# A change to a kernel

A Trainium2 kernel in raw Bass. Each change is traced through the code before it is run; then its result is given, and at the end why.

## The inputs

From the reference program:

~~~python
D_MODEL = 1024
BATCH = 1
SEQ = 512
DEPTH = 2
DEC_BATCH = 1
DEC_SEQ = 32
PAST_LEN = 512
CHUNK = 64
QBLK = 128
EPS = 1e-6
MLA_HEADS = 8
NOPE_DIM = 64
ROPE_DIM = 32
V_DIM = 64
Q_LORA = 384
KV_LORA = 256
ROPE_THETA = 10000.0
MLA_SCALE = (NOPE_DIM + ROPE_DIM) ** -0.5
DSA_HEADS = 8
DSA_KV_HEADS = 2
DSA_GROUP = DSA_HEADS // DSA_KV_HEADS
DSA_HEAD_DIM = 64
DSA_SCALE = DSA_HEAD_DIM ** -0.5
IDX_HEADS = 8
IDX_DIM = 64
IDX_W_SCALE = (IDX_HEADS ** -0.5) * (IDX_DIM ** -0.5)
TOPK_MAX = 256
NUM_BUCKETS = 32
MAX_DISTANCE = 128
W_A = MLA_HEADS * V_DIM
W_B = DSA_HEADS * DSA_HEAD_DIM
SPLIT_SIZES = (Q_LORA, KV_LORA, ROPE_DIM, W_A,
               W_B, DSA_KV_HEADS * DSA_HEAD_DIM, DSA_KV_HEADS * DSA_HEAD_DIM,
               IDX_HEADS * IDX_DIM, IDX_DIM, IDX_HEADS, W_B,
               D_MODEL, D_MODEL)
IN_WIDTH = sum(SPLIT_SIZES)
kernel_name = "hybrid_mla_dsa_streaming_step"
_drawn_inputs = setup_inputs
def setup_inputs(seed: int = 0) -> dict:
    key = jax.random.key(seed)
    ks = jax.random.split(key, 24)
    nrm = jax.random.normal
    f32 = jnp.float32
    H = MLA_HEADS
    return {
        "x_prompt": nrm(ks[0], (BATCH, SEQ, D_MODEL), f32),
        "x_sample": nrm(ks[1], (DEC_BATCH, DEC_SEQ, D_MODEL), f32),
        "c_prompt": nrm(ks[2], (BATCH, D_MODEL), f32),
        "c_sample": nrm(ks[3], (DEC_BATCH, D_MODEL), f32),
        "cache_ckv": nrm(ks[4], (DEPTH, DEC_BATCH, PAST_LEN, KV_LORA), f32),
        "cache_krope": nrm(ks[5], (DEPTH, DEC_BATCH, PAST_LEN, ROPE_DIM), f32),
        "cache_kb": nrm(ks[6], (DEPTH, DEC_BATCH, PAST_LEN, DSA_KV_HEADS, DSA_HEAD_DIM), f32),
        "cache_vb": nrm(ks[7], (DEPTH, DEC_BATCH, PAST_LEN, DSA_KV_HEADS, DSA_HEAD_DIM), f32),
        "cache_kidx": nrm(ks[8], (DEPTH, DEC_BATCH, PAST_LEN, IDX_DIM), f32),
        "w_ada": nrm(ks[9], (DEPTH, D_MODEL, 3 * D_MODEL), f32) * (0.5 * D_MODEL ** -0.5),
        "b_ada": nrm(ks[10], (DEPTH, 3 * D_MODEL), f32) * 0.01,
        "g_norm": 1.0 + 0.02 * nrm(ks[11], (DEPTH, D_MODEL), f32),
        "w_in": nrm(ks[12], (DEPTH, D_MODEL, IN_WIDTH), f32) * D_MODEL ** -0.5,
        "g_qnorm": 1.0 + 0.02 * nrm(ks[13], (DEPTH, Q_LORA), f32),
        "w_uq": nrm(ks[14], (DEPTH, Q_LORA, H * (NOPE_DIM + ROPE_DIM)), f32) * Q_LORA ** -0.5,
        "g_kvnorm": 1.0 + 0.02 * nrm(ks[15], (DEPTH, KV_LORA), f32),
        "w_ukv": nrm(ks[16], (DEPTH, KV_LORA, H * (NOPE_DIM + V_DIM)), f32) * KV_LORA ** -0.5,
        "w_oa": nrm(ks[17], (DEPTH, W_A, D_MODEL), f32) * W_A ** -0.5,
        "w_ob": nrm(ks[18], (DEPTH, W_B, D_MODEL), f32) * W_B ** -0.5,
        "w_out": nrm(ks[19], (DEPTH, D_MODEL, D_MODEL), f32) * D_MODEL ** -0.5,
        "rel_bias": nrm(ks[20], (NUM_BUCKETS, DSA_HEADS), f32) * 0.5,
        "g_final": 1.0 + 0.02 * nrm(ks[21], (D_MODEL,), f32),
    }
def setup_inputs(seed=0):
    import zlib
    import numpy as np
    out = dict(_drawn_inputs(seed))
    spreads = {}
    factors = {'cache_ckv': 5.827,
     'cache_krope': 8.0,
     'cache_kb': 3.404,
     'cache_vb': 2.799,
     'cache_kidx': 3.151,
     'b_ada': 4.138,
     'g_norm': 2.914,
     'g_qnorm': 8.0,
     'w_uq': 3.434,
     'g_kvnorm': 2.855,
     'rel_bias': 5.596,
     'g_final': 2.743}
    for name, (base, spread) in spreads.items():
        noise = np.random.default_rng([zlib.crc32(name.encode()), seed]).standard_normal(out[name].shape)
        drawn = base * np.exp(spread * noise) if base else spread * noise
        out[name] = __import__('jax').numpy.asarray(drawn.astype(out[name].dtype))
    for name, factor in factors.items():
        out[name] = (out[name] * factor).astype(out[name].dtype)
    return out
~~~

## The kernel

This version passes the check below. Parts that the changes do not touch are left out, as marked.

~~~python
from contextlib import ExitStack
import numpy as np
import concourse.bass as bass
from concourse import mybir
from concourse.alu_op_type import AluOpType as ALU
F32 = mybir.dt.float32
BF16 = mybir.dt.bfloat16
F32R = mybir.dt.float32r
ACT = mybir.ActivationFunctionType
AX = mybir.AxisListType
P = 128
D = 1024
TP, TS = 512, 32
NT = TP + TS
HF = NT // 2
PAST = 512
DEPTH = 2
KD = D // P
NH = 8
NOPE, ROPE, VD = 64, 32, 64
QL, KVL = 384, 256
# ... lines 22 to 33 left out
NQ = TP // P
DOFF, ND = 543, 672
EARLY_GB = 2
FIRST_DSA = 2 + NH * NQ
# ... lines 38 to 48 stand in the diff
    t += [("ukt", n, 64, 1024) for n in range(2)]
# ... lines 50 to 62 stand in the diff
def fill_places():
    places, jobs = {}, fillers()
    dense = len(jobs) - 32
    for i, j in enumerate(jobs):
        places.setdefault(FIRST_DSA + i - dense if i >= dense else i * (FIRST_DSA - 2) // (dense - 1), []).append(j)
    return places
def fillers():
    f = [("gb", t, b) for t in range(EARLY_GB, 4) for b in range(2)]
    f += [("qb", t, b) for t in range(4) for b in range(2)] + [("kb", 0, b) for b in range(2)]
    f += [("ma", t, b) for t in range(8) for b in range(2)]
# ... lines 73 to 79 stand in the diff
    j += [("uk", t, 0) for t in range(4)] + [("uv", t, 0) for t in range(4)]
    j += [("uqr", r, b) for r in range(2) for b in range(2)]
    j += [("uqn", t, b) for t in range(4) for b in range(2)]
    j += fillers()
    for f in range(8):
# ... lines 85 to 90 stand in the diff
    s = [("ms", m, 0) for m in range(2)]
    s += [("mp", h, i) for h in range(NH) for i in range(NQ)]
# ... lines 93 to 100 left out
def half(b):
    return slice(b * HF, (b + 1) * HF)
def build(nc, A):
# ... lines 104 to 107 left out
    job_no = {j: i for i, j in enumerate(jobs)}
    steps = attention_steps()
    NS = len(steps)
    splits = [(k, n) for k, n, _, _ in tiles if k in SPLIT]
    split_no = {tile: i for i, tile in enumerate(splits)}
    fill_at = fill_places()
    off, offs = 0, {}
    for k, n, p, w in stored_tiles():
        offs[k, n] = off
        off += p * w
    with ExitStack() as ctx:
        def sb(name, shape, dt=F32):
            return ctx.enter_context(nc.sbuf_tensor(name, shape, dt))
        def sem(name):
            return ctx.enter_context(nc.semaphore(name))
        h_hi = sb("h_hi", [P, KD, NT], F32R)
        h_lo = sb("h_lo", [P, KD, NT], F32R)
        w_hi = sb("w_hi", [P, 2, SLOT], F32R)
        w_lo = sb("w_lo", [P, 2, SLOT], F32R)
# ... lines 127 to 130 left out
        gate_a = sb("gate_a", [P, 4, NT])
        gate_b = sb("gate_b", [P, 4, NT])
# ... lines 133 to 141 left out
        qi = wide[:, 4352:4352 + 4 * NT].rearrange("p (a t) -> p a t", a=4)
# ... lines 143 to 148 left out
        th_b = wide[:, 4352:8704].rearrange("p (a t) -> p a t", a=8)
        qb = sb("qb", [P, 4, NT])
        kb = sb("kb", [P, NT])
        vb = sb("vb", [P, NQ, P])
        wi = sb("wi", [P, 5, NH])
        ckv = sb("ckv", [P, 2, NT])
# ... lines 155 to 165 left out
        probs = sb("probs", [P, 3, NT])
        cq = probs
        pT = sb("pT", [P, 2, 5 * P])
        rstd = [pT[:, n, 0:NT] for n in range(2)]
        logit = sb("logit", [P, 2, NT])
# ... lines 171 to 176 left out
        ring = sb("ring", [P, RING, SLOT])
# ... lines 178 to 200 left out
        ps = ctx.enter_context(nc.psum_tensor("ps", [P, 2, 512], F32))
# ... lines 202 to 204 left out
        def w(kind, n):
            return ring[:, slot_of[kind, n], :]
# ... lines 207 to 213 stand in the diff
            for g in range(2):
                last = dve.scalar_tensor_tensor(out=mod[:, 0:16, g], in0=mod[:, 0:16, g], scalar=0.5,
# ... lines 216 to 230 left out
        s_xout = sem("x_in_dram")
        s_four = sem("four_ada_tiles_used")
# ... lines 233 to 239 stand in the diff
        s_st = sem("first_summed")
        s_rt = sem("first_root")
        s_pre = sem("prelude_vector")
        ada_pair = [buf.rearrange("p a t -> p (a t)")[:, o:o + 2 * D].rearrange("p (a k) -> p a k", a=2)
                    for buf, o in ((bias_p, 0), (bias_p, 2 * D), (gate_a, 0), (qb, 0), (ring, 0))]
        ada_pair += [wide[:, o:o + 2 * D].rearrange("p (a k) -> p a k", a=2) for o in (4352, 4352 + 2 * D, 4352 + 4 * D)]
        pool_tiles = (2, 4, 7, 9, 12)
# ... lines 247 to 252 stand in the diff
            repeat_f = pT[0:TS, 1, 3 * P:4 * P]
            @block.sync
            def _(sp):
                sp.dma_start(silu_c[:, :, :], bass.AP(tensor=A["c"].tensor, offset=0, ap=[[0, P], [D, 2], [1, D]])
                             ).then_inc(s_c, 16)
                for dst, src in ((relb[:, :], A["relb"]), (onehot, A["onehot"])):
                    sp.dma_start(dst, src).then_inc(s_bias_in, 16)
                for g in range(8):
# ... lines 261 to 263 left out
                    if g == 1:
                        for dst, src in ((ones[:, :], A["ones"]), (xT, A["xT"])):
                            sp.dma_start(dst, src).then_inc(s_x, 16)
                o = offs["kx", 0]
                sp.dma_start(ring[:, 2, :], A["wts"][DEPTH - 1, o:o + P * SLOT].rearrange("(p w) -> p w", p=P)
                             ).then_inc(s_kx0, 16)
                for dst, src in ((b_ada[:, :], A["b_ada"][DEPTH - 1]), (g_x[:, :], A["g_x"][DEPTH - 1]),
                                 (masks_f, A["masks"]), (repeat_f, A["repeat"]),
                                 (ident[:, :], A["ident"]), (swap[:, :], A["swap"]), (rope_cos[:, :], A["cos"]), (rope_sin[:, :], A["sin"]),
                                 (g_fin[:, :], A["g_fin"])):
                    sp.dma_start(dst, src).then_inc(s_const, 16)
                sp.dma_start(x_dram, A["xT"]).then_inc(s_xout, 16)
# ... lines 276 to 281 stand in the diff
                    tensor=scratch.tensor, offset=DOFF - 384 - (P - 1), ap=[[1, P], [ND, NH], [1, TP]])).then_inc(s_btab, 16)
                for r in range(4):
                    sp.dma_start(bias_s[TS * r:TS * r + TS, :, :], bass.AP(
# ... lines 285 to 287 left out
            def _(pe):
# ... lines 289 to 300 left out
            def _(act):
# ... lines 302 to 305 left out
                act.activation(tmp[0:NH, :, :].rearrange("p a t -> p (a t)")[:, 0:ND].rearrange("p (b n) -> p b n", b=2),
                               turned[0:NH, :, 0:ND // 2], ACT.Copy).then_inc(s_bsb, 1)
# ... lines 308 to 324 left out
                act.wait_ge(s_st, KD)
                act.wait_ge(s_pre, 1)
# ... lines 327 to 334 stand in the diff
                pool.wait_ge(s_brow, 1)
                for n, t in enumerate(pool_tiles):
                    pool.wait_ge(s_first[t // 2], 16)
                    for g in range(2):
                        if 2 * n + g >= 4:
# ... lines 340 to 347 stand in the diff
                def link(ins):
                    chain[0] += 1
# ... lines 350 to 357 left out
                for t in range(16):
# ... lines 359 to 367 left out
                    if t == 3:
                        dve.sem_inc(s_four, 1)
# ... lines 370 to 374 left out
        s_w = [sem(f"weights_loaded{r}") for r in range(RING)]
        s_par = sem("layer_vectors_loaded")
        s_cache = sem("cache_loaded")
        s_whi = sem("weights_hi_ready")
        s_wlo = sem("weights_lo_ready")
        s_hs = sem("h_shifted")
        s_hhi = sem("h_hi_ready")
        s_hp = sem("h_lo_odd")
        s_he = sem("h_lo_even")
        s_raw = sem("raw_keys_copied")
        s_swp = sem("rotary_key_swapped")
        s_wtn = sem("index_weights_turned")
# ... lines 387 to 392 stand in the diff
        s_ada = sem("ada_tile_done")
        s_xsq = sem("x_squared")
        s_xsum = sem("x_squares_added")
# ... lines 396 to 401 stand in the diff
        s_kx = sem("index_keys_ready")
        s_kxc = sem("key_copies_ready")
# ... lines 404 to 434 left out
        s_oev = sem("output_bank_read")
# ... lines 436 to 439 left out
        s_vch = sem("vector_chain")
# ... lines 441 to 447 stand in the diff
        nums = [s.num for s in looped]
        assert max(nums) - min(nums) + 1 == len(nums)
        isteps = [(i, h) for i in (1, 2, 3, 4) for h in range(NH)]
        def index_banks(n):
            return (ps, turned)[n % 2]
# ... lines 453 to 470 left out
        for j, i in job_no.items():
            k, t, _ = j
# ... lines 473 to 480 left out
        added = {job: n + 1 for n, job in enumerate(j for j in last_order() if j[0])}
        with nc.Fori(0, DEPTH) as layer:
            with nc.Block() as block:
                @block.sync
                def _(sp):
# ... lines 486 to 492 stand in the diff
                                sp.dma_start(xT[:, 4 * g:4 * g + 4, :], x_dram[:, 4 * g:4 * g + 4, :]).then_inc(s_xld[g], 16)
                        if n >= RING:
                            sp.wait_ge(*used_up[tiles[n - RING][0:2]])
                        o = offs[kind, t]
                        sp.dma_start(ring[0:p, n % RING, 0:width],
                                     A["wts"][layer, o:o + p * width].rearrange("(p w) -> p w", p=p)
                                     ).then_inc(s_w[n % RING], 16)
                        if n == 4:
                            sp.wait_ge(s_xin, KD)
                            for dst, src in ((ck_s[:, :, 0:PAST], A["ckT"]), (cv_s[:, 0:4, :], A["ckv"]),
# ... lines 503 to 505 left out
                                sp.dma_start(dst, src[layer]).then_inc(s_cache, 16)
                    sp.wait_ge(s_lno, 1)
                    sp.dma_start(A["o_ckv"][layer], ckv[:, :, :]).then_inc(s_out, 16)
                    sp.wait_ge(s_kx, 2)
                    sp.dma_start(A["o_kr"][layer], kr[64:96, :]).then_inc(s_out, 16)
                    sp.wait_ge(s_vb, 2)
                    sp.dma_start(A["o_vbp"][layer], vb[:, :, :]).then_inc(s_out, 16)
                    sp.dma_start(A["o_vbs"][layer], vb_s[0:TS, 4, :]).then_inc(s_out, 16)
                    sp.wait_ge(s_qkb, 10)
                    sp.dma_start(A["o_kb"][layer], kb[:, :]).then_inc(s_out, 16)
                    sp.wait_ge(s_out, 16 * 14)
                @block.tensor
                def _(pe):
                    def loaded(kind, n):
                        pe.wait_ge(s_w[slot_of[kind, n]], 16 * load_no[kind, n])
                    def bank(job):
                        i = job_no[job]
# ... lines 523 to 533 stand in the diff
                    def project(job):
                        kind, t, b = job
                        pe.wait_ge(s_wlo, split_no[kind, t] + 1)
                        out = bank(job)
# ... lines 538 to 554 stand in the diff
                            for b in range(2):
                                last = pe.matmul(turned[0:ROPE, b, 0:HF], swap[64:96, 64:96], raw_kw[64:96, half(b)],
                                                 start=True, stop=True)
                            last.then_inc(s_swp, 1)
# ... lines 559 to 562 left out
                            last.then_inc(s_wtn, 1)
                    for b in range(2):
                        project(("vb", 0, b))
                    pe.wait_ge(s_kx, 2)
                    for n, (i, h) in enumerate(isteps):
                        if h % 2 == 0 and i == 1:
                            pe.wait_ge(s_iq, 2 * (h // 2) + 2)
# ... lines 570 to 724 left out
                    def values(s):
# ... lines 726 to 749 left out
                        if s == 1:
                            pe.wait_ge(s_oev, 1)
# ... lines 752 to 758 left out
                    for s in range(NS + 3):
                        if s < NS:
                            scores(s)
                        if 0 <= s - 2 < NS:
                            turn(s - 2)
                        if s - 3 >= 0:
# ... lines 765 to 781 stand in the diff
                @block.scalar
                def _(act):
# ... lines 784 to 788 left out
                    def full(job):
                        i = job_no[job]
                        act.wait_ge(s_full, i + 1)
                        return pj[i % 3]
                    def free(ins, job):
                        ins.then_inc(s_free[job_no[job] % 3], 1)
# ... lines 795 to 797 left out
                    def gate(job):
# ... lines 799 to 804 left out
                        act.activation(tmp[:, n % 2, HF:NT], src, ACT.Copy).then_inc(s_gin, 1)
                        act.wait_ge(s_gin, 2 * n + 2)
                        act.sem_inc(s_free[job_no[job] % 3], 1)
                    prepared = [0]
# ... lines 809 to 820 stand in the diff
                            if k >= 5:
                                act.wait_ge(s_hp, (k - 3) // 2)
                            dst = squares[:, k // 2 % 2, :]
                        else:
                            dst = h_hi[:, k, :]
                        act.activation(dst[:, 0:TP], tmp[:, k % 2, 0:TP], ACT.Identity, bias=mod[:, k, 0:1])
                        last = act.activation(dst[:, TP:NT], tmp[:, k % 2, TP:NT], ACT.Identity, bias=mod[:, k, 1:2])
                        if k % 2:
                            last.then_inc(s_hs, 1)
# ... lines 830 to 844 stand in the diff
                            for n in range(5):
                                m = P if n < 4 else TS
                                last = act.activation(wi[0:m, n, :], po[0:m, NH * n:NH * n + NH], ACT.Copy, scale=IDX_SCALE)
                            last.then_inc(s_wi, 1)
                    act.wait_ge(s_kx, 2)
                    act.dma_start(A["o_ki"][layer], ki[0:64, :]).then_inc(s_out, 16)
                    for b in range(2):
                        job = ("vb", 0, b)
                        act.activation(raw_v[:, half(b)], full(job)[:, 0:HF], ACT.Copy).then_inc(s_vbf, 1)
                        act.wait_ge(s_vbf, b + 1)
                        act.sem_inc(s_free[job_no[job] % 3], 1)
# ... lines 856 to 965 left out
                    def project_out(job):
# ... lines 967 to 988 left out
                        act.sem_inc(s_free[job_no[job] % 3], 1)
                    for s in range(NS + 2):
                        if s < NS:
# ... lines 992 to 1003 stand in the diff
                        act.wait_ge(s_xup, n + 1)
                        if f >= 3:
                            act.wait_ge(s_xsum, added[f - 2, b])
                        act.activation(squares[:, f % 2 if f else 2, half(b)], xT[:, f, half(b)],
                                       ACT.Square).then_inc(s_xsq, 1)
                        if b:
                            act.dma_start(x_dram[:, f, :], xT[:, f, :]).then_inc(s_out, 16)
                        if (f, b) in ((6, 1), (7, 1)):
                            act.wait_ge(s_xst, f - 5)
                            act.activation(rstd[0][:, half(f - 6)], ps[:, f - 6, 0:HF], ACT.Sqrt,
                                           bias=eps[:, :], scale=1.0 / D).then_inc(s_xrt, 1)
                @block.vector
                def _(dve):
                    chain = [0]
                    def link(ins):
# ... lines 1019 to 1021 left out
                    def full(job):
                        i = job_no[job]
                        dve.wait_ge(s_full, i + 1)
                        return pj[i % 3]
                    def free(ins, job):
                        ins.then_inc(s_free[job_no[job] % 3], 1)
                    def h_rest(k):
                        dve.wait_ge(s_hhi, k + 1)
# ... lines 1030 to 1033 left out
                        last.then_inc(s_he, 1)
                        dve.wait_ge(s_he, k // 2 + 1)
                    for k in range(KD):
                        if k % 2 and k >= 3:
                            dve.wait_ge(s_hs, (k - 1) // 2)
# ... lines 1039 to 1175 left out
                    def adaptive(n, g):
                        if g == 0:
                            dve.wait_ge(s_w[slot_of["ada", n]], 16 * load_no["ada", n])
                        dve.tensor_tensor_reduce(unread, w("ada", n)[:, 0:D], silu_c[:, g, :],
                                                 1.0, 0.0, ALU.mult, ALU.add, mod[:, n, g:g + 1]).then_inc(s_ada, 1)
                        dve.wait_ge(s_ada, 2 * n + g + 1)
# ... lines 1182 to 1195 left out
                    for g in range(2):
                        last = dve.scalar_tensor_tensor(out=mod[:, 16:24, g], in0=mod[:, 16:24, g], scalar=0.5,
# ... lines 1198 to 1203 stand in the diff
                            ja, jb = ("ya", f, b), ("yb", f, b)
                            free(dve.scalar_tensor_tensor(out=probs[:, 0, 0:HF], in0=th_a[:, f, half(b)], scalar=1.0,
                                                          in1=full(ja)[:, 0:HF], op0=ALU.add, op1=ALU.mult), ja)
                            link(dve.scalar_tensor_tensor(out=probs[:, 1, 0:HF], in0=th_b[:, f, half(b)], scalar=1.0,
# ... lines 1208 to 1218 stand in the diff
                            dve.wait_ge(s_xsq, n + 1)
                            acc = squares[:, 2, half(b)]
                            dve.tensor_tensor(acc, acc, squares[:, f % 2, half(b)], ALU.add).then_inc(s_xsum, 1)
                            dve.wait_ge(s_xsum, added[f, b])
                    for n, (f, b) in enumerate(last_order()):
                        dve.wait_ge(s_xld[f // 4], 16)
# ... lines 1225 to 1236 left out
                        dve.sem_inc(s_free[job_no[job] % 3], 1)
# ... lines 1238 to 1244 left out
                    for b in range(2):
                        dve.wait_ge(s_xrt, b + 1)
# ... lines 1247 to 1249 left out
                def _(pool):
                    split = [0]
                    def rest(count=1):
                        for _ in range(count):
# ... lines 1254 to 1265 stand in the diff
                    rest(2)
                    pool.wait_ge(s_wlo, 3)
                    pool.wait_ge(s_cache, 16 * 7)
                    pool.wait_ge(s_kx, 2)
                    pool.tensor_copy(ki_s[0:64, TP:NT], ki[0:64, TP:NT])
                    pool.tensor_copy(ki_s[64:128, TP:NT], ki[64:128, TP:NT])
                    pool.tensor_copy(kr_s[64:96, TP:NT], kr[64:96, TP:NT]).then_inc(s_kxc, 1)
                    pool.wait_ge(s_kxc, 1)
                    rest(4)
# ... lines 1275 to 1293 left out
                    pool.tensor_copy(ck_s[:, :, TP:NT], ckv[:, :, TP:NT]).then_inc(s_gch, 1)
# ... lines 1295 to 1299 left out
                    for t in range(EARLY_GB, 4):
                        for b in range(2):
                            gate(gate_b, t, b)
                        rest()
                    rest(5)
                    pool.wait_ge(s_qkb, 10)
# ... lines 1306 to 1316 stand in the diff
        f_out = sem("final_stored")
        with nc.Block() as block:
            @block.vector
            def _(dve):
                for k in range(KD):
# ... lines 1322 to 1324 left out
            def _(sp):
                for k in range(KD):
                    sp.wait_ge(f_y, k + 1)
                    sp.dma_start(A["o_y"][:, k, :], (gate_a, gate_b)[k // 4][:, k % 4, :]).then_inc(f_out, 16)
                sp.wait_ge(f_out, 16 * KD)
# ... lines 1330 to 1354 left out
def _tile(wm, cols):
    wm = wm[:, cols]
    return wm.reshape(-1, P, wm.shape[1]).transpose(1, 0, 2)
def _weights(l, w_ada, w_in, w_uq, w_ukv, w_oa, w_ob, w_out):
    r = np.arange
    pair = lambda base, t: np.concatenate([base + 64 * t + r(64), base + 64 * (t + 4) + r(64)])
    span = lambda base, t: base + P * t + r(P)
# ... lines 1362 to 1366 left out
             "vb": _tile(w_in[l], O_VB + r(P)),
             "kb": _tile(w_in[l], O_KB + r(P))}
    spans = {"qi": O_QI, "ga": O_GA, "ckv": O_CKV, "cq": O_CQ, "ma": O_MA, "mb": O_MB}
    parts = []
    for kind, t, p, width in stored_tiles():
        if kind == "ada":
# ... lines 1373 to 1378 stand in the diff
        elif kind in spans:
            a = _tile(w_in[l], span(spans[kind], t))
        elif kind in ("gb", "qb"):
            a = _tile(w_in[l], pair(O_GB if kind == "gb" else O_QB, t))
# ... lines 1383 to 1397 left out
def kernel(x_prompt, x_sample, c_prompt, c_sample, cache_ckv, cache_krope, cache_kb, cache_vb, cache_kidx,
# ... lines 1399 to 1402 left out
     g_norm, w_in, g_qnorm, w_uq, g_kvnorm, w_ukv, w_oa, w_ob, w_out, rel_bias, g_final) = (
# ... lines 1404 to 1411 left out
    ins.update(
# ... lines 1413 to 1415 left out
        wts=np.stack([_weights(l, w_ada, w_in, w_uq, w_ukv, w_oa, w_ob, w_out) for l in range(DEPTH)]),
        ckT=cache_ckv[:, 0].reshape(DEPTH, PAST, 2, P).transpose(0, 3, 2, 1),
        ckv=cache_ckv[:, 0].reshape(DEPTH, 4, P, KVL).transpose(0, 2, 1, 3),
        krT=cache_krope[:, 0].transpose(0, 2, 1),
        kbT=cache_kb[:, 0].reshape(DEPTH, PAST, P).transpose(0, 2, 1),
        vb=cache_vb[:, 0].reshape(DEPTH, 4, P, P).transpose(0, 2, 1, 3),
        kiT=cache_kidx[:, 0].transpose(0, 2, 1))
    outs = {"o_ckv": [DEPTH, P, 2, NT], "o_kr": [DEPTH, ROPE, NT], "o_vbp": [DEPTH, P, NQ, P], "o_vbs": [DEPTH, TS, P],
# ... lines 1424 to 1426 left out
    arrays, A = {}, {}
    for name, a in ins.items():
        arrays[f"in_{name}"] = a = np.ascontiguousarray(a)
        A[name] = nc.dram_tensor(f"in_{name}", a.shape, mybir.dt.from_np(a.dtype), kind="ExternalInput").ap()
    for name, shape in outs.items():
        A[name] = nc.dram_tensor(f"out_{name}", shape, F32, kind="ExternalOutput").ap()
# ... lines 1433 to 1447 left out
~~~

## The check

Each version is built for the chip and then run in the instruction-level simulator with its race detector on. The run must end, and the outputs must be finite and agree with the reference within bounds. A version can fail by a data race, a semaphore race, a deadlock, NaN or inf, wrong values, a read of memory that it has not written, or a refusal by the build. The simulator fills memory that was never written with NaN and refuses most reads of bytes that still belong to an earlier tile.

## Change 1, to the kernel above

~~~diff
--- before.py
+++ after.py
@@ -38,11 +38,11 @@
 ADA_STEP = 6
 RING = 3
 SLOT = 1024
-SPLIT = ("kx", "qi", "vb", "ga", "ckv", "cq", "gb", "qb", "kb", "ma", "mb", "wx")
+SPLIT = ("kx", "qi", "vb", "ga", "ckv", "cq", "gb", "qb", "kb", "ma", "mb", "wo", "wx")
 O_CQ, O_CKV, O_KR, O_GA, O_QB, O_KB, O_VB, O_QI, O_KI, O_WI, O_GB, O_MA, O_MB = (
     0, 384, 640, 672, 1184, 1696, 1824, 1952, 2464, 2528, 2536, 3048, 4072)
 def weight_tiles():
-    t = [("qi", n, P, 1024) for n in range(4)] + [("vb", 0, P, 1024)]
+    t = [("qi", n, P, 1024) for n in range(1, 4)] + [("vb", 0, P, 1024)]
     t += [("ga", n, P, 1024) for n in range(4)] + [("ckv", n, P, 1024) for n in range(2)]
     t += [("cq", n, P, 1024) for n in range(3)] + [("gb", n, P, 1024) for n in range(4)]
     t += [("uk", 0, P, 1024), ("uv", 0, P, 1024)] + [("uq", n, P, 768) for n in range(3)]
@@ -50,13 +50,13 @@
     second = {(k, n): s for s, jobs in fill_places().items() for k, n, b in jobs if b}
     used = [tile for tile in second]
     need = {("uvs", 0): 3}
-    for tile, before in zip(used[2:] + [("wx", 0), ("wx", 1)], used):
+    for tile, before in zip(used[2:] + [("wo", 0), ("wo", 1)], used):
         need[tile] = second[before] + 1
     for n in range(24):
         need["ada", n] = ADA_STEP + 2 * n
     t += [(k, n, P, 1024) for k, n in sorted(need, key=need.get)]
-    t += [("wo", n, P, 1024) for n in range(8)] + [("wx", n, P, 1024) for n in range(2, 8)]
-    t += [("kx", 0, P, 1024)]
+    t += [("wo", n, P, 1024) for n in range(2, 8)] + [("wx", n, P, 1024) for n in range(8)]
+    t += [("kx", 0, P, 1024), ("qi", 0, P, 1024)]
     return t
 def stored_tiles():
     return sorted(weight_tiles(), key=lambda tile: tile[0] != "ada")
@@ -73,7 +73,7 @@
     f += [("mb", t, b) for t in range(8) for b in range(2)]
     return f
 def bank_jobs():
-    j = [("kx", 0, b) for b in range(2)] + [("qi", t, b) for t in range(4) for b in range(2)]
+    j = [("kx", 0, 0), ("kx", 0, 1), ("qi", 0, 0)] + [("qi", t, b) for t in range(1, 4) for b in range(2)]
     j += [("vb", 0, b) for b in range(2)]
     for k, n in (("ga", 4), ("ckv", 2), ("cq", 3), ("gb", EARLY_GB)):
         j += [(k, t, b) for t in range(n) for b in range(2)]
@@ -85,6 +85,8 @@
         j += [(k, f, b) for b in range(2) for k in ("ya", "yb")]
     j += [("wx", f, b) for f, b in last_order()]
     return j
+def last_job(tile):
+    return ("yb" if tile[0] == "wo" else tile[0], tile[1], 1)
 def last_order():
     return [(f, b) for f in range(6) for b in range(2)] + [(6, 0), (7, 0), (6, 1), (7, 1)]
 def attention_steps():
@@ -207,7 +209,7 @@
         def w8(kind, n):
             return w(kind, n)[:, 0:1024].rearrange("p (k c) -> p k c", k=8)
         def part_of(part, tile):
-            return part[:, (split_no[tile] + 1) % 2, :].rearrange("p (k c) -> p k c", k=8)
+            return part[:, split_no[tile] % 2, :].rearrange("p (k c) -> p k c", k=8)
         x_dram = nc.dram_tensor("x_between", [P, KD, NT], F32, kind="Internal").ap()
         scratch = nc.dram_tensor("bias_rows", [NH, ND], F32, kind="Internal").ap()
         def modulation(dve, link):
@@ -233,7 +235,8 @@
         s_tanh = sem("c_tanh")
         s_silu = sem("c_silu")
         s_kx0 = sem("first_kx_loaded")
-        s_kx0h = sem("first_kx_hi_ready")
+        s_qi0 = sem("first_qi_loaded")
+        s_first_hi = sem("first_tiles_hi_ready")
         s_prod = sem("ada_products")
         s_sum = sem("ada_sums")
         s_sq = sem("first_squared")
@@ -247,6 +250,7 @@
         summed = ck_s.rearrange("p a t -> p (a t)")[:, 0:D]
         th = gate_b.rearrange("p a t -> p (a t)")[:, 0:2 * D].rearrange("p (a k) -> p a k", a=2)
         prod = [th[:, 0, :], th[:, 1, :]] + [buf.rearrange("p a t -> p (a t)")[:, 0:D] for buf in (probs, ckv)]
+        first_raw = ((ring[:, 2, :], s_kx0), (logit.rearrange("p a t -> p (a t)")[:, 0:SLOT], s_qi0))
         with nc.Block() as block:
             onehot = probs[0:NBK, 0:2, :].rearrange("p a t -> p (a t)")[:, 0:ND]
             masks_f = pT[:, 1, 0:3 * P].rearrange("p (a c) -> p a c", a=3)
@@ -276,6 +280,9 @@
                 sp.wait_ge(s_bsb, 1)
                 sp.dma_start(scratch, tmp[0:NH, :, :].rearrange("p a t -> p (a t)")[:, 0:ND]).then_inc(s_bout, 16)
                 sp.wait_ge(s_bout, 16)
+                o = offs["qi", 0]
+                sp.dma_start(first_raw[1][0], A["wts"][DEPTH - 1, o:o + P * SLOT].rearrange("(p w) -> p w", p=P)
+                             ).then_inc(s_qi0, 16)
                 sp.wait_ge(s_four, 1)
                 sp.wait_ge(s_prod, 2)
                 sp.dma_start(bias_p[:, :, :], bass.AP(
@@ -327,8 +334,9 @@
                 act.activation(rstd[0].rearrange("p (b t) -> p b t", b=2), ps[:, :, 0:HF], ACT.Sqrt,
                                bias=eps[:, :], scale=1.0 / D).then_inc(s_rt, 1)
                 sums(2 * len(pool_tiles) - summed_up[0])
-                act.wait_ge(s_kx0, 16)
-                act.activation(w_hi[:, 0, :], ring[:, 2, :], ACT.Copy).then_inc(s_kx0h, 1)
+                for n, (raw, loaded) in enumerate(first_raw):
+                    act.wait_ge(loaded, 16)
+                    act.activation(w_hi[:, n, :], raw, ACT.Copy).then_inc(s_first_hi, 1)
             @block.gpsimd
             def _(pool):
                 pool.wait_ge(s_silu, 2)
@@ -340,8 +348,9 @@
                             pool.wait_ge(s_sum, 2 * n + g - 3)
                         pool.tensor_tensor(prod[(2 * n + g) % 4], ada_pair[t // 2][:, t % 2, :], silu_c[:, g, :],
                                            ALU.mult).then_inc(s_prod, 1)
-                pool.wait_ge(s_kx0h, 1)
-                pool.tensor_tensor(w_lo[:, 0, :], ring[:, 2, :], w_hi[:, 0, :].bitcast(F32), ALU.subtract)
+                for n, (raw, _) in enumerate(first_raw):
+                    pool.wait_ge(s_first_hi, n + 1)
+                    pool.tensor_tensor(w_lo[:, n, :], raw, w_hi[:, n, :].bitcast(F32), ALU.subtract)
             @block.vector
             def _(dve):
                 chain = [0]
@@ -387,6 +396,10 @@
         s_vb = sem("v_ready")
         s_vbf = sem("v_copied")
         s_vtn = sem("v_turned")
+        s_gahi = sem("output_a_hi_ready")
+        s_galo = sem("output_a_lo_ready")
+        s_gbhi = sem("output_b_hi_ready")
+        s_gblo = sem("output_b_lo_ready")
         s_mhi = sem("merged_hi_ready")
         s_mlo = sem("merged_lo_ready")
         s_xld = [sem(f"x_loaded_back{g}") for g in range(2)]
@@ -396,6 +409,7 @@
         s_xst = sem("x_squares_summed")
         s_xrt = sem("x_root_taken")
         s_xin = sem("x_scaled")
+        s_q01 = sem("second_half_of_qi0")
         s_full = sem("bank_full")
         s_free = [sem(f"bank_free{b}") for b in range(3)]
         s_iq = sem("index_queries_ready")
@@ -441,7 +455,7 @@
         s_ach = sem("scalar_chain")
         s_gch = sem("pool_chain")
         s_out = sem("outputs_stored")
-        looped = [*s_w, s_whi, s_wlo, s_hs, s_hhi, s_hp, s_he, s_raw, s_swp, s_wtn, s_vb, s_vbf, s_vtn, s_mhi, s_mlo, *s_xld, s_par, s_cache, s_ada, s_xsq, s_xsum, s_xst, s_xrt, s_xin, s_full, *s_free, s_iq, s_kx, s_kxc,
+        looped = [*s_w, s_whi, s_wlo, s_hs, s_hhi, s_hp, s_he, s_raw, s_swp, s_wtn, s_vb, s_vbf, s_vtn, s_gahi, s_galo, s_gbhi, s_gblo, s_mhi, s_mlo, *s_xld, s_par, s_cache, s_ada, s_xsq, s_xsum, s_xst, s_xrt, s_xin, s_q01, s_full, *s_free, s_iq, s_kx, s_kxc,
                   s_kr8, s_wi, s_isc, s_irl, s_iac, s_sel, s_gin, s_gad, s_gat, s_lat, s_lsq, s_lst, s_lrt, s_lno, s_ctr,
                   s_ctc, s_kv, s_qn, s_qrw, s_qsw, s_qr, s_qap, s_qac, s_sco, s_max, s_exp, s_pro, s_ptt, s_ptc, s_pv, s_oat,
                   s_oev, s_qkb, s_mth, s_m, s_xup, s_vch, s_ach, s_gch, s_out]
@@ -486,7 +500,7 @@
                     for dst, src in ((b_ada, A["b_ada"]), (g_x, A["g_x"]), (g_q, A["g_q"]), (g_kv, A["g_kv"])):
                         sp.dma_start(dst[:, :], src[layer]).then_inc(s_par, 16)
                     for n, (kind, t, p, width) in enumerate(tiles):
-                        if (kind, t) == ("wx", 5):
+                        if (kind, t) == ("wx", 3):
                             sp.wait_ge(s_xout, 16)
                             for g in range(2):
                                 sp.wait_ge(s_m, 8 * g + 8)
@@ -523,11 +537,11 @@
                         if i >= 3:
                             pe.wait_ge(s_free[i % 3], i // 3)
                         return pj[i % 3]
-                    def three(out, tile, k, b):
+                    def three(out, tile, k, b, first=0, stop=KD - 1):
                         hi, lo = part_of(w_hi, tile)[:, k, :], part_of(w_lo, tile)[:, k, :]
-                        pe.matmul(out, hi, h_hi[:, k, half(b)], start=(k == 0), stop=False)
+                        pe.matmul(out, hi, h_hi[:, k, half(b)], start=(k == first), stop=False)
                         pe.matmul(out, lo, h_hi[:, k, half(b)], start=False, stop=False)
-                        return pe.matmul(out, hi, h_lo[:, k, half(b)], start=False, stop=(k == KD - 1))
+                        return pe.matmul(out, hi, h_lo[:, k, half(b)], start=False, stop=(k == stop))
                     def new_squares(b):
                         pe.wait_ge(s_xsum, added[7, b])
                         pe.matmul(ps[:, b, 0:HF], ones[:, :], squares[:, 2, half(b)], start=True, stop=True).then_inc(s_xst, 1)
@@ -538,17 +552,22 @@
                         for k in range(KD):
                             if job == ("wx", 7, 1) and k == KD // 2:
                                 new_squares(0)
+                            if job == ("wx", 0, 0):
+                                pe.wait_ge(s_mlo, k + 1)
+                            elif job == ("wx", 0, 1):
+                                pe.wait_ge(s_mlo, KD + k + 1)
                             last = three(out[:, 0:HF], (kind, t), k, b)
                         last.then_inc(s_full, 1)
-                    outs = [bank(("kx", 0, b)) for b in range(2)]
+                    outs = [(("kx", 0), b, bank(("kx", 0, b))) for b in range(2)]
+                    outs += [(("qi", 0), 0, bank(("qi", 0, 0))), (("qi", 0), 1, ps[:, 0, :])]
                     for k in range(KD):
                         pe.wait_ge(s_hp if k % 2 else s_he, k // 2 + 1)
-                        for b in range(2):
-                            last = three(outs[b][:, 0:HF], ("kx", 0), k, b)
+                        for n, (tile, b, out) in enumerate(outs):
+                            last = three(out[:, 0:HF], tile, k, b)
                             if k == KD - 1:
-                                last.then_inc(s_full, 1)
+                                last.then_inc(s_full if n < 3 else s_q01, 1)
                     for t in range(4):
-                        for b in range(2):
+                        for b in range(2 if t else 0):
                             project(("qi", t, b))
                         if t == 0:
                             pe.wait_ge(s_raw, 2)
@@ -765,17 +784,16 @@
                             values(s - 3)
                         for job in fill_at.get(s, ()):
                             project(job)
-                    pe.wait_ge(s_oev, 3 + 2 * NH)
                     for f in range(8):
-                        loaded("wo", f)
-                        for b in range(2):
-                            for a, (kind, src) in enumerate((("ya", gate_a), ("yb", gate_b))):
+                        pe.wait_ge(s_wlo, split_no["wo", f] + 1)
+                        for b in range(2):
+                            for a, kind in enumerate(("ya", "yb")):
                                 out = bank((kind, f, b))
-                                for k in range(4):
-                                    last = pe.matmul(out[:, 0:HF], w8("wo", f)[:, 4 * a + k, :], src[:, k, half(b)],
-                                                     start=(k == 0), stop=(k == 3))
+                                if f == 0:
+                                    pe.wait_ge(s_galo if a == 0 else s_gblo, 4 if a == 0 else 4 * b + 4)
+                                for k in range(4 * a, 4 * a + 4):
+                                    last = three(out[:, 0:HF], ("wo", f), k, b, 4 * a, 4 * a + 3)
                                 last.then_inc(s_full, 1)
-                    pe.wait_ge(s_mlo, 16)
                     for f, b in last_order():
                         project(("wx", f, b))
                     new_squares(1)
@@ -809,12 +827,13 @@
                     def prepare():
                         n = prepared[0]
                         prepared[0] += 1
-                        if n >= 1:
-                            before = splits[n - 2] if n >= 2 else ("kx", 0)
-                            act.wait_ge(s_full, job_no[(*before, 1)] + 1)
+                        if n == 1:
+                            act.wait_ge(s_q01, 1)
+                        else:
+                            act.wait_ge(s_full, job_no[last_job(splits[n - 2] if n else ("kx", 0))] + 1)
                         tile = splits[n]
                         act.wait_ge(s_w[slot_of[tile]], 16 * load_no[tile])
-                        act.activation(w_hi[:, (n + 1) % 2, :], w(*tile), ACT.Copy).then_inc(s_whi, 1)
+                        act.activation(w_hi[:, n % 2, :], w(*tile), ACT.Copy).then_inc(s_whi, 1)
                     for k in range(KD):
                         act.wait_ge(s_xin, k + 1)
                         if k % 2:
@@ -830,15 +849,17 @@
                             act.wait_ge(s_hs, (k + 1) // 2)
                             last = act.activation(h_hi[:, k, :], dst, ACT.Copy)
                         last.then_inc(s_hhi, 1)
-                        if k == 3:
-                            prepare()
                     prepare()
                     for t in range(4):
                         for b in range(2):
                             job = ("qi", t, b)
-                            act.activation(qi[:, t, half(b)], full(job)[:, 0:HF], ACT.Copy).then_inc(s_iq, 1)
+                            if (t, b) == (0, 1):
+                                act.wait_ge(s_q01, 1)
+                            src = ps[:, 0, :] if (t, b) == (0, 1) else full(job)
+                            act.activation(qi[:, t, half(b)], src[:, 0:HF], ACT.Copy).then_inc(s_iq, 1)
                             act.wait_ge(s_iq, 2 * t + b + 1)
-                            act.sem_inc(s_free[job_no[job] % 3], 1)
+                            if (t, b) != (0, 1):
+                                act.sem_inc(s_free[job_no[job] % 3], 1)
                         prepare()
                         if t == 1:
                             act.wait_ge(s_wtn, 1)
@@ -992,12 +1013,24 @@
                             exp(s)
                         if s >= 2:
                             turn_out(s - 2)
+                        if s == NS:
+                            act.wait_ge(s_oev, 2 + NH)
+                            for t in range(4):
+                                act.activation(h_hi[:, t, :], gate_a[:, t, :], ACT.Copy).then_inc(s_gahi, 1)
                         for job in fill_at.get(s - 1, ()):
                             filler(job)
-                    for f in range(8):
-                        for b in range(2):
+                    for b in range(2):
+                        act.wait_ge(s_oev, (2 if b == 0 else 3) + 2 * NH)
+                        for t in range(4):
+                            act.activation(h_hi[:, 4 + t, half(b)], gate_b[:, t, half(b)], ACT.Copy).then_inc(s_gbhi, 1)
+                    for f in range(6):
+                        prepare()
+                    prepare()
+                    prepare()
+                    for b in range(2):
+                        for f in range(8):
                             act.wait_ge(s_m, 2 * f + b + 1)
-                            act.activation(h_hi[:, f, half(b)], probs[:, 2, half(b)], ACT.Copy).then_inc(s_mhi, 1)
+                            act.activation(h_hi[:, f, half(b)], th_b[:, f, half(b)], ACT.Copy).then_inc(s_mhi, 1)
                     for n, (f, b) in enumerate(last_order()):
                         if b == 0 and prepared[0] < len(splits):
                             prepare()
@@ -1198,6 +1231,11 @@
                                                         in1=b_ada[:, 16:24], op0=ALU.mult, op1=ALU.add)
                     link(last)
                     link(dve.tensor_scalar(mod[:, 16:24, :], mod[:, 16:24, :], 0.5, None, ALU.mult))
+                    for b in range(2):
+                        for t in range(4):
+                            dve.wait_ge(s_gbhi, 4 * b + t + 1)
+                            dve.tensor_tensor(h_lo[:, 4 + t, half(b)], gate_b[:, t, half(b)],
+                                              h_hi[:, 4 + t, half(b)].bitcast(F32), ALU.subtract).then_inc(s_gblo, 1)
                     dve.wait_ge(s_mth, 32)
                     for f in range(8):
                         for b in range(2):
@@ -1208,11 +1246,14 @@
                                                           in1=full(jb)[:, 0:HF], op0=ALU.add, op1=ALU.mult))
                             dve.sem_inc(s_free[job_no[jb] % 3], 1)
                             dve.wait_ge(s_free[job_no[ja] % 3], job_no[ja] // 3 + 1)
-                            if f:
-                                dve.wait_ge(s_mlo, 2 * f + b - 1)
-                            dve.tensor_tensor(probs[:, 2, half(b)], probs[:, 0, 0:HF], probs[:, 1, 0:HF],
+                            dve.tensor_tensor(th_b[:, f, half(b)], probs[:, 0, 0:HF], probs[:, 1, 0:HF],
                                               ALU.add).then_inc(s_m, 1)
                             dve.wait_ge(s_m, 2 * f + b + 1)
+                    for b in range(2):
+                        for f in range(8):
+                            dve.wait_ge(s_mhi, 8 * b + f + 1)
+                            dve.tensor_tensor(h_lo[:, f, half(b)], th_b[:, f, half(b)], h_hi[:, f, half(b)].bitcast(F32),
+                                              ALU.subtract).then_inc(s_mlo, 1)
                     def add_squares(n):
                         f, b = last_order()[n]
                         if f:
@@ -1254,12 +1295,10 @@
                             n = split[0]
                             split[0] += 1
                             pool.wait_ge(s_whi, n + 1)
-                            slot = (n + 1) % 2
+                            slot = n % 2
                             pool.tensor_tensor(w_lo[:, slot, :], w(*splits[n]), w_hi[:, slot, :].bitcast(F32),
                                                ALU.subtract).then_inc(s_wlo, 1)
                     for k in range(1, KD, 2):
-                        if k == 5:
-                            rest()
                         pool.wait_ge(s_hhi, k + 1)
                         last = pool.tensor_tensor(h_lo[:, k, :], squares[:, k // 2 % 2, :], h_hi[:, k, :].bitcast(F32),
                                                   ALU.subtract).then_inc(s_hp, 1)
@@ -1306,11 +1345,10 @@
                     pool.tensor_copy(kb_s[:, TP:NT], kb[:, TP:NT]).then_inc(s_gch, 1)
                     pool.tensor_copy(qb_s[:, :].rearrange("p (a q) -> p a q", a=4), qb[:, :, TP:NT]).then_inc(s_gch, 1)
                     rest(16)
-                    for f in range(8):
-                        for b in range(2):
-                            pool.wait_ge(s_mhi, 2 * f + b + 1)
-                            pool.tensor_tensor(h_lo[:, f, half(b)], probs[:, 2, half(b)], h_hi[:, f, half(b)].bitcast(F32),
-                                               ALU.subtract).then_inc(s_mlo, 1)
+                    for t in range(4):
+                        pool.wait_ge(s_gahi, t + 1)
+                        pool.tensor_tensor(h_lo[:, t, :], gate_a[:, t, :], h_hi[:, t, :].bitcast(F32),
+                                           ALU.subtract).then_inc(s_galo, 1)
                     rest(len(splits) - split[0])
             nc.all_engine_barrier(sems_to_clear=range(min(nums), max(nums) + 1))
         f_y = sem("final_ready")
@@ -1373,6 +1411,8 @@
             a = w_ada[(l + 1) % DEPTH if t < 16 else l][:, span(0, t)].T
         elif kind in whole:
             a = whole[kind]
+        elif (kind, t) == ("qi", 0):
+            a = _tile(w_in[(l + 1) % DEPTH], span(O_QI, 0))
         elif kind == "kx":
             a = np.concatenate([_tile(w_in[(l + 1) % DEPTH], np.concatenate([O_KI + r(64), O_KR + r(32), O_WI + r(NH)])),
                                 np.zeros((P, KD, 24), np.float32)], axis=2)
~~~

### Trace

1. Hunks in order.
- `SPLIT` gains "wo".
- Tiles: ("qi",0) moves to the end; ("wo",0..1) take the early places of ("wx",0..1).
- `bank_jobs` loses ("qi",0,1).
- New `last_job`: a "wo" tile maps to "yb".
- `part_of` slot becomes `split_no % 2`.
- New prelude semaphores `s_qi0`, `s_first_hi`; `first_raw` adds `logit` as staging.
- Prelude: DMA of qi0, copy to `w_hi[:, 1]`, subtract to `w_lo[:, 1]`.
- New looped semaphores `s_gahi`, `s_galo`, `s_gbhi`, `s_gblo`, `s_q01`.
- The `xT` reload is issued at ("wx",3).
- PE: `three` takes first/stop; `s_mlo` waits move into `project`; four opening groups, one in `ps[:, 0]`; ya/yb read `w_hi`, `w_lo`, `h_hi`, `h_lo`; the waits on `s_oev` and `s_mlo >= 16` go.
- ACT: new `prepare` waits; gate copies into `h_hi`; eight `prepare()`; merged copies from `th_b`, b-major.
- DVE: gate_b residuals, merged sum into `th_b`, merged residuals.
- Pool: slot `n % 2`; gate_a residuals.
- Host: qi0 comes from layer l+1.

2. Split numbering. Order of split tiles: qi1-3 (0-2), vb (3), ga (4-7), ckv (8-9), cq (10-12), gb (13-16), 21 further filler tiles (17-37), wo0-7 (38-45), wx0-7 (46-53), kx (54), qi0 (55). Total 56. kx sits in slot 0, qi0 in slot 1, which matches the prelude's `w_hi[:, n, :]`. Before the change qi0 was split 0, so qi1 was 1 with slot (1+1)%2 = 0; now it is 0 with slot 0. All middle tiles keep their slots.

3. Prelude staging. `logit` holds 2·544 = 1088 columns, 1024 are used. The printed `ada_pair` and `prod` lists do not use `logit`. ACT waits `s_qi0 >= 16`, Pool waits `s_first_hi >= 2` before the second subtract. `s_first_hi` has one incrementing engine. `A["wts"][DEPTH-1]` holds layer (1+1)%2 = 0. Correct layer.

4. Opening matmuls. Jobs kx0, kx1, qi00 take `pj[0..2]`, indices below 3, no wait. The fourth group writes `ps[:, 0, 0:272]`, one 2 KiB bank, with `start` at k = 0. Is `ps[:, 0]` still being read? The prior reader is the Sqrt on ACT in the prelude or the previous layer, separated by the block end or barrier. `project(("qi",0,·))` formerly waited `s_wlo >= 1`; qi0 is now split before the barrier, so none is needed.

5. Later writers of `ps[:, 0]`. ACT copies it after `s_q01 >= 1` and increments `s_iq` to 2. Index step n = 0 uses `ps`, and PE waits `s_iq >= 2*(0)+2` = 2 first. That closes it. The swap goes to `turned`, the index weights to `po`.

6. Early prepares. `prepare` n = 0 overwrites slot 0 (kx) after `s_full >= 2`, the last kx matmul; the remaining opening matmuls read slot 1 only. n = 1 waits `s_q01`. n = 2 waits job ("qi",1,1). ACT order: prepare 0, evacuate t = 0, prepare 1, evacuate t = 1 (needs split 0), prepare 2. One call was removed on ACT and one `rest()` on Pool, matching the removed qi0 split. `rest(2)` now covers qi1, qi2; the line ahead of it is left out, and `pool.wait_ge(s_wlo, 3)` in the old code needed three with the k = 5 call, giving 1 + 2 = 3 before. Does it now hold only 2? The hunk at old line 1254 prints 12 lines ending inside the odd-k loop at 1265, and `rest(2)` follows at 1266, so Pool has issued only those.

7. Count that on the spot. Old code: `rest()` at k = 5 splits n = 0, `rest(2)` splits n = 1, 2, and `s_wlo` reaches 3; `pool.wait_ge(s_wlo, 3)` waits for Pool's own third subtract. New code: the k = 5 call is gone, `rest(2)` splits n = 0, 1, and `s_wlo` reaches 2. The hunk list has no change to `pool.wait_ge(s_wlo, 3)` nor to `rest(2)`. Lines 1254 to 1265 of the old file: `n = split[0]`, `split[0] += 1`, the wait, `slot`, two lines of subtract, `for k`, `if k == 5`, `rest()`, the wait, two lines of subtract. Twelve lines, none with another `rest`. Lines 1249 to 1253 are printed and hold only the definitions. No hidden call exists between `split = [0]` and the wait.

8. Who else increments `s_wlo`? The only printed increment is inside `rest`, on Pool. The next `rest(4)` stands after the wait on the same queue. `s_wlo` is in `looped` and starts at 0 in layer 0; the prelude subtracts increment nothing. The semaphore is used as `split_no + 1` by PE, so another incrementer in the omitted lines would break that count in the passing code. Pool stops at `pool.wait_ge(s_wlo, 3)` with the value at 2 for ever.

9. Does the numbering allow another reading? The printed line numbers belong to the version before the change, and step 7's 1 + 2 = 3 agrees exactly with the constant there. With one call fewer the constant is unreachable. PE then blocks at `project(("qi",3,0))`, which waits `s_wlo >= split_no + 1` = 3. ACT blocks in `full(("qi",3,0))`. DVE and SP block on their dependants.

10. Is a fault met before the stall? Executed up to there: prelude, h split, opening groups, qi1, qi2. Pool's split 0 writes `w_lo[:, 0]` after `s_whi >= 1`, itself after the kx jobs. Split 1 writes `w_lo[:, 1]` after `s_q01`. `s_free` counts derive from `job_no`: job 3 (qi1,0) waits `s_free[0] >= 1` from the kx0 evacuation, job 5 waits `s_free[2] >= 1` from ACT's qi00 copy. The kx evacuation lines are left out. ACT reads `ps` bank 0 while PE writes `pj` banks only. No race shows here.

11. Build checks. ACT copies fp32 SBUF into float32r `h_hi`, DVE and Pool subtract into `h_lo`; all operands are SBUF starting at partition 0, so no PSUM operand reaches Pool. `job_no[last_job(("qi",0))]` is never looked up in `prepare`, since n - 2 stays at or below 53. The `used_up` table at lines 470 to 480 is left out. `looped` follows declaration contiguity with the five new semaphores added.

12. The late phase, briefly, never reached. ACT overwrites `h_hi[:, 0:4]` at s = NS after `s_oev >= 10`, with the last filler's order resting on omitted lines. The merged copy for f = 0 follows the prepare of wx1, which waits ("yb",7,1), so the ya/yb reads of `h_hi` are complete. DVE's residuals wait `s_mhi`; PE waits `s_mlo` per k. `th_b[:, f]` is rewritten after `link` on its reader.

13. Weighing. The unreachable `pool.wait_ge(s_wlo, 3)` holds on every schedule, early in layer 0, and precedes everything in step 12. No printed line gives a build refusal or an earlier race. The forecast is a deadlock on Pool, spreading to PE at the qi3 projection.

Verdict before the run: it deadlocks (chance of passing: 5 in 100).

### Result

The version deadlocked.

~~~text
DeadlockException: Deadlock detected!
simulate(): machine quiescent with 7 timeline(s) still parked — deadlock:
  Core 0: PL waits for an instruction of its own.
  The program has branches, so an instruction said to be still to come may never run.
  Core 0: PL is stuck at I-7551 (EventSemaphore, just before kernel.py:1309): weights_lo_ready (Sem135) is 2 and must be >= 3. PL I-7546 (TensorTensor, kernel.py:1299) adds 1 on each pass of its loop, and PL is stuck in that loop at I-7551; 55 more instructions would add to it.
  Core 0: SP is stuck at I-7839 (FusedRegOps, just before kernel.py:511): weights_lo_ready (Sem135) is 2 and must be >= 3. PL I-7546 (TensorTensor, kernel.py:1299) adds 1 on each pass of its loop, and PL is stuck in that loop at I-7551; 55 more instructions would add to it.
  Core 0: PE is stuck at I-1136 (EventSemaphore, just before kernel.py:542): weights_lo_ready (Sem135) is 2 and must be >= 3. PL I-7546 (TensorTensor, kernel.py:1299) adds 1 on each pass of its loop, and PL is stuck in that loop at I-7551; 55 more instructions would add to it.
  Core 0: DVE is stuck at I-6206 (TensorScalarPtr, kernel.py:1104): index_relu_ready (Sem171) is 0 and must be >= 1. ACT I-5024 (Activation, kernel.py:883) would add 1, but comes 14 instructions after I-4996, where ACT is stuck; 31 more instructions would add to it.
  Core 0: ACT is stuck at I-4996 (Activation, kernel.py:859): bank_full (Sem161) is 7 and must be >= 8. PE I-1013 (Matmult, kernel.py:544) adds 1 on each pass of its loop, and PE is stuck in that loop at I-1136; 146 more instructions would add to it.
~~~

## Trying a fix

Steps 6 to 9 found it: PL at I-7551 holds `weights_lo_ready` at 2 under a stale 3; PE and SP await the same count. Likely also: at (7, 0) the added `prepare()` for qi0 awaits wx (7, 1), whose `new_squares(0)` awaits ACT's later square.

~~~diff
--- before.py
+++ after.py
@@ -1033,5 +1033,5 @@
                             act.activation(h_hi[:, f, half(b)], th_b[:, f, half(b)], ACT.Copy).then_inc(s_mhi, 1)
                     for n, (f, b) in enumerate(last_order()):
-                        if b == 0 and prepared[0] < len(splits):
+                        if ((b == 0 and f < 7) or (f, b) == (7, 1)) and prepared[0] < len(splits):
                             prepare()
                         act.wait_ge(s_xup, n + 1)
@@ -1304,5 +1304,5 @@
                                                   ALU.subtract).then_inc(s_hp, 1)
                     rest(2)
-                    pool.wait_ge(s_wlo, 3)
+                    pool.wait_ge(s_wlo, 2)
                     pool.wait_ge(s_cache, 16 * 7)
                     pool.wait_ge(s_kx, 2)
~~~

Pool's two subtracts now meet its wait, and `rest(4)` goes on with qi3, vb, ga0 and ga1, as before the change. Preparing qi0 at (7, 1) lets ACT square (7, 0) first, so `new_squares(0)` can proceed; eight calls still end at 56 splits, if 48 stand before that loop. The late gate and merge phase has not run yet, and left-out aliases or counts there are the main risk; a pass is likelier than not. Chance of passing: 77 in 100.

The patched version passed the check.

The run confirms that the two hunks together pass; the patched version was not run on a chip. The count of 2 cures the reported stall. The first hunk was not tested alone, and its count of 48 earlier `prepare()` calls rests on left-out lines. On that count it breaks a circular wait rather than quieting the check. No part of the change is given up.

## Why change 1 failed

The rule comes from the code: the only printed increment of `s_wlo` is the subtract inside `rest` on Pool, one per split, so Pool's own wait on it can be met only by `rest` calls ahead of it on that queue. Before the change the `k == 5` call supplied one of the three.

The second rule: an engine may not wait for the end of a job that itself waits, directly or through another engine, for work which that engine issues later. Before the change ("kx", 0) was the last split, and its `prepare()` waited for ("wx", 6, 1), which has no `new_squares` inside. The added last split, ("qi", 0), waits for ("wx", 7, 1), which has one.

A chip would hang too at the first wait, because the printed code has no increment that can arrive (not run).

The trace in hindsight. Step 7 decided it, with step 8 ruling out another incrementer among the printed lines. Step 9 named the PE and ACT stalls that the message reports.

Step 9 is false in one clause: "DVE and SP block on their dependants". SP waits on `weights_lo_ready` itself, and DVE waits on its producer, ACT I-5024. Step 10 is false in saying that PE writes `pj` banks only: after the opening groups PE also writes `turned` with the swap matmuls, as step 5 notes. Step 6 calls the line ahead of `rest(2)` left out, but it stands in the diff, as the same step then finds. Step 7 is false in calling line 1249 printed: lines 1247 to 1249 are left out. Its count stands, because `split = [0]` comes after them. Step 11 counts lines 471 and 472, which are printed, among the left-out lines.

Steps 3, 5 and 10 to 12 rested partly on left-out lines. The failing run settles only that the build accepted the kernel and that no race was reported before the stall. The patched version passed through step 12's phase with no race reported.

The trace missed a second stall there, which no run showed by itself. With 48 splits prepared before the last loop, a count that rests on left-out lines, ACT would reach split 55 at (7, 0) and wait for ("wx", 7, 1) ahead of the Square that this job's `new_squares(0)` needs. The patched version makes that call at (7, 1).

To carry over. When a change removes or moves a call that increments a counting semaphore, recount the increments that can reach every literal wait on that semaphore, including waits on unchanged lines of the incrementing engine's own queue. When it lengthens a list that a loop consumes, trace what the added last pass waits for.
